# A change to a kernel

A Trainium2 kernel in Tile. Each change is traced through the code before it is run; then its result is given, and at the end why.

## The inputs

From the reference program:

~~~python
D_MODEL = 1024
BATCH = 1
SEQ = 256
DEPTH = 2
N_MEM = 256
HEAD_DIM = 64
ROPE_THETA = 500000.0
ROPE_FRACTION = 4
RMS_EPS = 1e-6
NEG_INF = -1e30
TINY = 1e-20
DSA_HEADS = 8
DSA_IDX_HEADS = 8
DSA_IDX_DIM = 32
DSA_TOPK = 256
DSA_QBLOCK = 128
MOBA_HEADS = 8
MOBA_BLOCK = 256
MOBA_TOPK = 3
MOBA_QBLOCK = 32
NSA_HEADS = 16
NSA_GROUPS = 4
NSA_CMP_LEN = 32
NSA_CMP_STRIDE = 16
NSA_SEL_LEN = 64
NSA_SEL_TOPK = 16
NSA_WINDOW = 512
NSA_QBLOCK = 32
NSA_FORCE = 1e4
MEM_HEADS = 4
MEM_HEAD_DIM = 128
D_FF = ((8 * D_MODEL + 3 * 256 - 1) // (3 * 256)) * 256
AB_SIZES = (DSA_HEADS * HEAD_DIM, HEAD_DIM, HEAD_DIM, DSA_IDX_HEADS * DSA_IDX_DIM, DSA_IDX_DIM, DSA_IDX_HEADS, MOBA_HEADS * HEAD_DIM, MOBA_HEADS * HEAD_DIM, MOBA_HEADS * HEAD_DIM)
AB_WIDTH = sum(AB_SIZES)
AB_MIX_WIDTH = (DSA_HEADS + MOBA_HEADS) * HEAD_DIM
C_SIZES = (NSA_HEADS * HEAD_DIM,) + (NSA_GROUPS * HEAD_DIM,) * 6 + (NSA_HEADS * 3,)
C_WIDTH = sum(C_SIZES)
C_MIX_WIDTH = NSA_HEADS * HEAD_DIM
def setup_inputs(seed=0):
    out = dict(first_inputs(seed))
    for name, value in second_inputs(seed + 1).items():
        if name != "x":
            out[name + "_2"] = value
    return out
def setup_inputs(seed=0):
    import zlib
    import numpy as np
    out = dict(_drawn_inputs(seed))
    spreads = {}
    factors = {'norm_mem': 8.0,
     'norm_mem_src': 8.0,
     'dsa_q_norm': 8.0,
     'dsa_k_norm': 8.0,
     'moba_q_norm': 8.0,
     'moba_k_norm': 6.549,
     'nsa_q_norm': 8.0,
     'nsa_kcmp_norm': 8.0,
     'nsa_ksel_norm': 8.0,
     'nsa_kwin_norm': 8.0,
     'nsa_cmp_pos_k': 8.0,
     'mem_q_norm': 8.0,
     'mem_k_norm': 8.0,
     'norm1_g_2': 3.481,
     'pool_scale_2': 8.0,
     'conv_b_2': 14.545,
     'rg_b_r_2': 44.74,
     'rg_b_i_2': 64.0,
     'norm2_g_2': 12.571,
     'router_group_b_2': 28.091,
     'router_expert_b_2': 44.747,
     'norm_f_g_2': 8.164}
    for name, (base, spread) in spreads.items():
        noise = np.random.default_rng([zlib.crc32(name.encode()), seed]).standard_normal(out[name].shape)
        drawn = base * np.exp(spread * noise) if base else spread * noise
        out[name] = jnp.asarray(drawn.astype(out[name].dtype))
    for name, factor in factors.items():
        out[name] = (out[name] * factor).astype(out[name].dtype)
    return out
~~~

## The kernel

This version passes the check below. Parts that the changes do not touch are left out, as marked.

~~~python
import numpy as np
from contextlib import ExitStack
import concourse.bass as bass
import concourse.tile as tile
from concourse import mybir
FT = mybir.dt.float32
FR = mybir.dt.float32r
BF = mybir.dt.bfloat16
I32 = mybir.dt.int32
AF = mybir.ActivationFunctionType
OP = mybir.AluOpType
AX = mybir.AxisListType
# ... lines 13 to 40 left out
class Kern:
# ... lines 42 to 85 left out
    def _split(self, j, half):
        key, want = self.plan[j]
        if not want:
            if half:
                self.spl[j] = self.rawt.pop(j)
# ... lines 91 to 100 left out
        else:
            self.spl[j][0].t.append(hi)
            self.spl[j][1].t.append(lo)
            self.rawt.pop(j)
    def wget(self, name, idx, r0, nk, c0, n, split=True):
        key = (name, tuple(idx), r0, nk, c0, n)
        if self.dry:
            self.order.append((key, split))
# ... lines 109 to 114 left out
        return self.spl.pop(i)
# ... lines 116 to 150 left out
    def tick(self, us=0.0):
        self.clk += us
        while self.defer and self.defer[0][0] <= self.clk:
            self.defer.pop(0)[1]()
# ... lines 155 to 160 left out
    def flush(self):
        while self.defer:
            due, fn = self.defer.pop(0)
# ... lines 164 to 167 left out
    def fill(self, us):
        end = self.clk + us
        while self.clk < end and self.fillers:
# ... lines 171 to 173 left out
            except StopIteration:
                self.fillers.pop(0)
# ... lines 176 to 178 left out
    def run(self, gen):
        for c in gen:
            self.tick(c)
# ... lines 182 to 195 left out
    def norm_tok(self, xf, outs=None):
# ... lines 197 to 200 left out
        for t in range(2):
# ... lines 202 to 214 left out
            xs.append(o)
# ... lines 216 to 252 left out
    def first_proj(self, xs, hname, specs, epi):
        w = []
        for name, idx, c0, n in specs:
            nk = 8 if n <= 256 else 4
            w.append([(k, self.wget(name, idx, k * 128, nk, c0, n)) for k in range(0, KT, nk)])
# ... lines 258 to 275 left out
    def outp(self, y, xh, xl, name, idx, r0, nk, start, stop, ts=(0, 1), hold=None):
        if hold:
            wh, wl = hold[0]
        else:
            wh, wl = self.wget(name, idx, r0, nk, 0, D)
            if hold is not None:
                hold.append((wh, wl))
# ... lines 283 to 535 left out
    def out_filler(self, name, y, OTh, OTl):
# ... lines 537 to 540 left out
        def add(c):
            self.fillers.append(gen(c, (0, 1) if c < 2 else (0,)))
# ... lines 543 to 545 left out
    def mixer_ab(self):
# ... lines 547 to 595 left out
        F = self.fillers
        F.append(self.proj_x(xT, "ab_w_in", (0,), 0, 512, qk_epi("qa", None, lambda d: self.stack_q(d, 8, lambda h: qaT[:, h:h + 4]))))
        F.append(self.proj_x(xT, "ab_w_in", (0,), 936, 512, qk_epi("qb", None, lambda d: self.stack_q(d, 8, lambda h: qbT[:, h:h + 4]))))
        F.append(self.proj_x(xT, "ab_w_in", (0,), 1448, 512, qk_epi("kb", self.kg["kb"], lambda d: self.stack_k(d, 8, lambda j: kbT[:, j]))))
        F.append(self.proj_x(xT, "ab_w_in", (0,), 1960, 512, v_epi(vb, "vb")))
        self.fill(6.0)
        idx_T()
        self.mem_T(0)
# ... lines 604 to 627 left out
                nc.vector.match_replace(out=work[t], in_to_replace=m8, in_values=work[t], imm_value=SENT)
            self.fill(1.3)
        nc.vector.tensor_scalar(work[1], work[1], SENT, None, op0=OP.is_equal)
        nc.vector.scalar_tensor_tensor(work[0], work[0], SENT, self.diag01, op0=OP.is_equal, op1=OP.mult)
        for t in range(2):
            nc.vector.tensor_scalar(selb[t], work[t], -1.0, -NEG, op0=OP.add, op1=OP.mult)
        K = self
        y = []
        self.need("vb")
        OTh = self.xt.tile([128, 8, S], FR, tag="xth", name="OTh")
        OTl = self.xt.tile([128, 8, S], FR, tag="xtl", name="OTl")
        class Unit:
            def __init__(u, h):
                u.h = h
                u.p, u.e = h // 2, h % 2
            def s(u):
                dsa = u.h < 8
                if dsa:
                    K.need("qa")
                    q, k = qaT[:, u.h, :], kaT[:, :, 0, :]
                else:
                    K.need("qb")
                    K.need("kb")
                    q, k = qbT[:, u.h - 8, :], kbT[:, :, u.h - 8, :]
                b = K.bank("S")
                if dsa:
                    K.mm(b[:, 0:128], K.identb, selb[0], True, False)
                    K.mm(b[:, 128:384], K.identb, selb[1], False, False)
                else:
                    K.mm(b[:, 0:128], K.identb, K.diagb, True, False)
                    K.mm(b[:, 256:384], K.identb, K.diagb, False, False)
                for j in range(2):
                    K.mm(b[:, 0:128], q[:, 0:128], k[:, j, 0:128], False, j == 1)
                for j in range(2):
                    K.mm(b[:, 128:384], q[:, 128:256], k[:, j, :], False, j == 1)
                K.tick(0.6)
                u.nm = K.sm.tile([128, 2], FT, tag="nm", name="nm", bufs=4)
                u.sm = K.sm.tile([128, 2], FT, tag="se", name="se", bufs=4)
                u.P = at.tile([128, 384], FT, tag="P", name="P", bufs=3)
                for t, sl in ((0, slice(0, 128)), (1, slice(128, 384))):
                    nc.vector.tensor_reduce(u.nm[:, t:t + 1], b[:, sl], axis=AX.X, op=OP.max, negate=True)
                for t, sl in ((0, slice(0, 128)), (1, slice(128, 384))):
                    nc.scalar.activation(u.P[:, sl], b[:, sl], AF.Exp, bias=u.nm[:, t:t + 1], accum_out=u.sm[:, t:t + 1])
            def a2(u):
                nc.vector.reciprocal(u.sm, u.sm)
                for t, sl in ((0, slice(0, 128)), (1, slice(128, 384))):
                    nc.vector.tensor_scalar(u.P[:, sl], u.P[:, sl], u.sm[:, t:t + 1], None, op0=OP.mult)
            def b(u):
                b = K.bank("PT")
                for i in range(3):
                    nc.tensor.transpose(b[:, i * 128:(i + 1) * 128], u.P[:, i * 128:(i + 1) * 128], K.ident)
                K.tick(0.33)
                u.PT = at.tile([128, 384], FT, tag="PT", name="PT", bufs=4)
                if u.e:
                    nc.vector.tensor_copy(u.PT, b[:, :384])
                else:
                    nc.scalar.activation(u.PT, b[:, :384], AF.Copy)
            def c(u):
                if not u.e:
                    u0[0] = u
                    return
                O = K.bank("O")
                for k in range(2):
                    for w in (u0[0], u):
                        es = slice(64 * w.e, 64 * w.e + 64)
                        if w.h < 8:
                            v = kvi[:, k, 64:128]
                        else:
                            K.need("vb")
                            v = vb[:, k, (w.h - 8) * 64:(w.h - 7) * 64]
                        if k == 0:
                            K.mm(O[es, 0:256], v, w.PT[:, 0:256], True, False)
                        else:
                            K.mm(O[es, 128:256], v, w.PT[:, 256:384], False, True)
                K.tick(0.75)
                nc.scalar.activation(OTh[:, u.p, :], O[:, :256], AF.Copy)
                nc.vector.tensor_tensor(OTl[:, u.p, :], O[:, :256], OTh[:, u.p, :], op=OP.subtract)
                if u.p % 2:
                    if not y:
                        K.need("vb")
# ... lines 708 to 718 stand in the diff
        kcD = at.tile([128, 4, 2, 16], FT, name="kcD")
        vcS = at.tile([16, 4, 64], FT, name="vcS")
        w2 = at.tile([64, 2, 64], FT, name="w2")
        posT = at.tile([128, 2, 32], FT, tag="PC", name="posT", bufs=2)
        cmpb = at.tile([128, 2, 2, 15], BF, name="cmpb")
        valid = at.tile([128, 2], FT, name="valid")
        ip = at.tile([128, 2, 2, 15], I32, name="ip")
        nc.gpsimd.iota(ip, pattern=[[-128, 2], [0, 2], [16, 15]], base=31, channel_multiplier=-1)
        nc.vector.tensor_scalar(cmpb, ip, 0.0, NEG, op0=OP.is_gt, op1=OP.mult)
        nc.vector.tensor_scalar(valid, ip[:, :, 0, 0], 0.0, None, op0=OP.is_le)
        nc.vector.memset(kcD, 0.0)
        for r in range(2):
            rs = slice(64 * r, 64 * r + 64)
            nc.scalar.dma_start(posT[rs], self.a["cmp_pos"])
        nc.scalar.dma_start(w2, self.a["cmp_w2"])
        qrT = at.tile([128, 16, S], FR, name="qrT")
        kswT = at.tile([128, 2, 4, 2, S], FR, name="kswT")
        vs = at.tile([128, 2, 256], FT, name="vs")
        vw = at.tile([128, 2, 256], FT, name="vw")
        kwt = at.tile([128, 2, 256], FT, tag="P", name="kwt", bufs=3)
        gts = at.tile([128, 2, 48], FT, name="gts")
        cT = [self.wk.tile([128, XW], FR, tag="xs", name="cT", bufs=3) for _ in range(2)]
        def kv_epi(t, b):
            self.stack_q([b], 8, lambda h: cT[h // 4][:, :4 * S].rearrange("p (g n) -> p g n", g=4), (t,), 2.5)
        def cmp_gen(j):
            wh, wl = self.wget("cmp_w1", (j,), 0, 32, 0, 64)
            hb = self.bank("hid")
            for l in range(32):
                rhs = cT[j][:, l:l + 79 * 16 + 1:16]
                self.mm(hb[:64, :80], wh[:, l, :], rhs, l == 0, False)
                self.mm(hb[:64, :80], wl[:, l, :], rhs, False, l == 31)
                if l % 8 == 7:
                    yield 1.0
            hc = at.tile([64, 1], FT, tag="hc", name="hc", bufs=2)
            nc.vector.tensor_copy(hc, hb[:64, 64:65])
            hs = at.tile([64, 64], FT, tag="hs", name="hs", bufs=2)
            nc.scalar.activation(hs, hb[:64, :64], AF.Silu, bias=hc)
            def second():
                ob = self.bank("c2")
                for g in range(4):
                    self.mm(ob[:15, g * 64:(g + 1) * 64], hs[:, g * 16:g * 16 + 15], w2[:, j, :], True, True)
                ov = ob[:15, :256].rearrange("p (g d) -> p g d", g=4)
                if j:
                    nc.scalar.activation(vcS[:15], ov, AF.Copy)
                    done.add("vc")
                    return
                kn = at.tile([16, 4, 2, 64], FT, tag="PC", name="kn", bufs=2)
                nc.scalar.activation(kn[:15, :, 0, :], ov, AF.Copy)
                sq = at.tile([16, 4, 64], FT, tag="PC", name="ksq", bufs=2)
                ss = at.tile([16, 4], FT, name="kss")
                v = kn[:15, :, 0, :]
                nc.vector.tensor_tensor(sq[:15], v, v, op=OP.mult)
                nc.vector.tensor_reduce(ss[:15], sq[:15], axis=AX.X, op=OP.add)
                nc.gpsimd.tensor_scalar(ss[:15], ss[:15], 1.0 / 64, EPS, op0=OP.mult, op1=OP.add)
                nc.gpsimd.tensor_tensor(ss[:15], ss[:15], self.mhalf[:15, :4], op=OP.pow)
                nc.vector.tensor_tensor(v, v, ss[:15, :, None].to_broadcast([15, 4, 64]), op=OP.mult)
                nc.vector.tensor_tensor(v, v, self.kg["kc"][:15, None, :].to_broadcast([15, 4, 64]), op=OP.mult)
                nc.vector.tensor_copy(kn[:15, :, 1, :], v)
                def T():
                    b = self.bank("kcT")
                    for g in range(4):
                        nc.tensor.transpose(b[:, g * 16:g * 16 + 15], kn[:15, g].rearrange("p r d -> p (r d)"), self.ident[:15, :15])
                    bv = b[:, :64].rearrange("p (g n) -> p g n", g=4)
                    for r in range(2):
                        rs = slice(64 * r, 64 * r + 64)
                        nc.vector.tensor_copy(kcD[rs, :, r, :15], bv[rs, :, :15])
                    done.add("kc")
                self.later(4.0, T)
            self.later(1.5, second)
        def k_norm_T(srcs, br, name):
            d = [self.wk.tile([128, 256], FT, tag="kn", name="knt", bufs=4) for t in range(2)]
            self.head_norm(srcs, 4, 64, self.kg[name], d)
            self.rope(d, 4, 64, name)
            def T():
                self.stack_k(d, 4, lambda j: kswT[:, j, :, br, :])
                done.add(name)
            self.later(6.0, T)
        def ks_epi(banks):
            k_norm_T([b[:, :256] for b in banks], 0, "ks")
        def v1_epi(banks):
# ... lines 799 to 833 left out
        self.run(self.proj_x(xT, "nsa_w_in", (0,), 0, 512, q_epi(0)))
        self.run(cmp_gen(0))
        self.run(cmp_gen(1))
        self.run(self.proj_x(xT, "nsa_w_in", (0,), 1536, 256, ks_epi, nk=8))
        self.run(self.proj_x(xT, "nsa_w_in", (0,), 1792, 448, v1_epi))
        self.run(self.proj_x(xT, "nsa_w_in", (0,), 2240, 368, v2_epi))
        F.append(self.proj_x(xT, "nsa_w_in", (0,), 512, 512, q_epi(1)))
# ... lines 841 to 872 left out
                    for e in range(2):
                        c = e * 256 + t * 128
                        nc.tensor.transpose(b[:15, c:c + 128], u.P[:, 2 * t + e, :], K.ident)
                K.tick(0.44)
                PCs[u.p] = at.tile([16, 2, S], FT, tag="PC", name="PC", bufs=2)
                nc.scalar.activation(PCs[u.p][:15], b[:15].rearrange("p (e n) -> p e n", e=2), AF.Copy)
            def c(u):
                pass
        class Unit:
            def __init__(u, h, t):
                u.h, u.t = h, t
                u.p, u.e, u.g = h // 2, h % 2, h // 4
            def s(u):
                K.need("ks")
                K.need("kw")
                t = u.t
                N = 256 if t else 128
                u.N = N
                b = K.bank("S")
                bv = b[:, :2 * N].rearrange("p (r n) -> p r n", r=2)
                K.mm(bv[:, :, N - 128:], K.identb, K.diagb[:, None, :].to_broadcast([128, 2, 128]), True, False)
                for j in range(2):
                    K.mm(bv, qrT[:, u.h, t * 128:(t + 1) * 128], kswT[:, j, u.g, :, 0:N], False, j == 1)
                K.tick(0.55 if t else 0.33)
                u.nm = K.sm.tile([128, 2], FT, tag="nm", name="nm", bufs=4)
                u.sm = K.sm.tile([128, 2], FT, tag="se", name="se", bufs=4)
                u.P = at.tile([128, 2, 256], FT, tag="P", name="P", bufs=3)
                nc.vector.tensor_reduce(u.nm, bv, axis=AX.X, op=OP.max, negate=True)
                for r in range(2):
                    nc.scalar.activation(u.P[:, r, :N], bv[:, r, :], AF.Exp, bias=u.nm[:, r:r + 1], accum_out=u.sm[:, r:r + 1])
            def a2(u):
                nc.vector.reciprocal(u.sm, u.sm)
                nc.vector.tensor_tensor(u.sm, u.sm, gts[:, u.t, 3 * u.h + 1:3 * u.h + 3], op=OP.mult)
                for r, eng in enumerate((nc.vector, nc.gpsimd)):
                    eng.tensor_scalar(u.P[:, r, :u.N], u.P[:, r, :u.N], u.sm[:, r:r + 1], None, op0=OP.mult)
            def b(u):
                if u.t == 0:
                    PTs[u.h] = K.wk.tile([128, XW], FT, tag="xs", name="PT", bufs=3)[:, :768].rearrange("p (r n) -> p r n", r=2)
                pt = PTs[u.h]
                b = K.bank("PT")
                nk = u.N // 128
                for r in range(2):
                    for k in range(nk):
                        c = r * u.N + k * 128
                        nc.tensor.transpose(b[:, c:c + 128], u.P[:, r, k * 128:(k + 1) * 128], K.ident)
                K.tick(0.22 * nk)
                bv = b[:, :2 * u.N].rearrange("p (r n) -> p r n", r=2)
                if u.t == 0:
                    nc.scalar.activation(pt[:, :, 0:128], bv, AF.Copy)
                else:
                    nc.scalar.activation(pt[:, 0, 128:384], bv[:, 0, :], AF.Copy)
                    nc.vector.tensor_copy(pt[:, 1, 128:384], bv[:, 1, :])
            def c(u):
                if not (u.e and u.t):
                    return
                K.need("v")
                K.need("vc")
                pt, pc = (PTs.pop(u.h - 1), PTs.pop(u.h)), PCs.pop(u.p)
                O = K.bank("O")
                gs = slice(u.g * 64, u.g * 64 + 64)
                es = [slice(0, 64), slice(64, 128)]
                for e in range(2):
                    K.mm(O[es[e], 0:256], vcS[:15, u.g, :], pc[:15, e, :], True, False)
                for k in range(2):
                    for r, v in enumerate((vs, vw)):
                        for e in range(2):
                            if k == 0:
                                K.mm(O[es[e], 0:256], v[:, 0, gs], pt[e][:, r, 0:256], False, False)
                            else:
                                K.mm(O[es[e], 128:256], v[:, 1, gs], pt[e][:, r, 256:384], False, r == 1)
                K.tick(2.0)
                nc.scalar.activation(OTh[:, u.p, :], O[:, :256], AF.Copy)
                nc.vector.tensor_tensor(OTl[:, u.p, :], O[:, :256], OTh[:, u.p, :], op=OP.subtract)
                if u.p % 2:
                    if not y:
                        y.append(K.new_y())
                    out_fill(u.p // 2)
        units = []
        for p in range(8):
            units.append(Cmp(p))
# ... lines 953 to 961 stand in the diff
                self.fill(0.5)
            elif self.defer:
                self.flush()
            else:
                raise RuntimeError(name)
    def rep(self, ap, n, w):
        return ap[:, None, :].to_broadcast([128, n, w])
    def mem_T(self, i):
        V = self.nc.vector
        ms = []
        for t in range(2):
            m = self.wk.tile([128, XW], FT, tag="xs", name="memx", bufs=3)
            self.nc.sync.dma_start(m[:, :D], self.a["mem"][0][t * 128:(t + 1) * 128, :])
            V.memset(m[:, D:D + 1], 0.032)
            ms.append(m)
        self.memT = self.split_T(self.norm_tok(ms, ms), f"m{i}")
    def mem_gain(self, i):
        gk = self.tp.tile([128, 128], FT, name=f"mgk{i}")
        self.nc.vector.scalar_tensor_tensor(gk, self.hp[:, 512 + 128 * i:640 + 128 * i], 128.0 ** -0.5,
                                            self.hp[:, 768 + 128 * i:896 + 128 * i], op0=OP.mult, op1=OP.mult)
        return gk
    def mem_kv(self, i):
        nc, mp, V = self.nc, self.mp, self.nc.vector
        kmT = mp.tile([128, 4, S], FT, tag="kmT", name="kmT", bufs=1)
        vm = mp.tile([128, 2, 512], FT, tag="vm", name="vm", bufs=1)
        self.kv = (kmT, vm)
        gk = self.mgk[i]
        hi, lo = self.memT
        def piece(c):
            wh, wl = self.wget("mem_w_kv", (i,), 0, 8, 256 * c, 256)
            b = self.bank("kv")
            for t in range(2):
                ts_ = slice(t * 128, (t + 1) * 128)
                for k in range(8):
                    self.mm3(b[:, t * 256:(t + 1) * 256], hi[:, k, ts_], lo[:, k, ts_], wh[:, k, :], wl[:, k, :], k == 0, k == 7)
                    if k % 4 == 3:
                        yield 1.3
            bs = [b[:, t * 256:(t + 1) * 256] for t in range(2)]
            if c >= 2:
                nc.scalar.activation(vm[:, :, 256 * (c - 2):256 * (c - 1)], b.rearrange("p (t n) -> p t n", t=2), AF.Copy)
                self.done.add(f"mkv{i}{c}")
                return
            d = [self.wk.tile([128, 256], FT, tag="kn", name="mkt", bufs=4) for t in range(2)]
            self.head_norm(bs, 2, 128, gk, d)
            def T():
                b = self.bank("kmT")
                for h in range(2):
                    for t in range(2):
                        o = h * 256 + t * 128
                        nc.tensor.transpose(b[:, o:o + 128], d[t][:, h * 128:(h + 1) * 128], self.ident)
                self.evac(kmT[:, 2 * c:2 * c + 2, :], b.rearrange("p (h n) -> p h n", h=2))
                self.done.add(f"mkv{i}{c}")
            self.later(4.0, T)
        return [piece(c) for c in range(4)]
    def mem_attn(self, i):
        nc, at, K = self.nc, self.at, self
        xs = self.norm_tok(self.xr)
        qT = at.tile([128, 4, S], FT, tag="qmT", name="qmT", bufs=1)
        def q_epi(t, b):
            d = at.tile([128, 512], FT, tag="mq", name="mq", bufs=2)
            self.head_norm([b], 4, 128, None, [d])
            def T():
                b = self.bank("tT")
                for k in range(4):
                    nc.tensor.transpose(b[:, k * 128:(k + 1) * 128], d[:, k * 128:(k + 1) * 128], self.ident)
                self.evac(qT[:, :, t * 128:(t + 1) * 128], b.rearrange("p (k n) -> p k n", k=4))
# ... lines 1028 to 1033 stand in the diff
        y = []
        OTh = at.tile([128, 4, S], FR, tag="mOh", name="mOh", bufs=1)
        OTl = at.tile([128, 4, S], FR, tag="mOl", name="mOl", bufs=1)
        hold = [[], []]
        class Unit:
            def __init__(u, h, t):
                u.h, u.t = h, t
            def s(u):
                K.need(f"mq{i}{u.t}")
                b = K.bank("S")
                K.mm(b[:, :256], qT[:, u.h, u.t * 128:(u.t + 1) * 128], kmT[:, u.h, :], True, True)
                K.tick(0.45)
                u.nm = K.sm.tile([128, 2], FT, tag="nm", name="nm", bufs=4)
                u.sm = K.sm.tile([128, 2], FT, tag="se", name="se", bufs=4)
                u.P = at.tile([128, 256], FT, tag="mP", name="mP", bufs=4)
                nc.vector.tensor_reduce(u.nm[:, :1], b[:, :256], axis=AX.X, op=OP.max, negate=True)
                nc.scalar.activation(u.P, b[:, :256], AF.Exp, bias=u.nm[:, :1], accum_out=u.sm[:, :1])
            def a2(u):
                nc.vector.reciprocal(u.sm[:, :1], u.sm[:, :1])
                nc.vector.tensor_scalar(u.P, u.P, u.sm[:, :1], None, op0=OP.mult)
            def b(u):
                b = K.bank("PT")
                for k in range(2):
                    nc.tensor.transpose(b[:, k * 128:(k + 1) * 128], u.P[:, k * 128:(k + 1) * 128], K.ident)
                K.tick(0.22)
                u.PT = at.tile([128, 256], FT, tag="mPT", name="mPT", bufs=4)
                K.evac(u.PT, b[:, :256])
            def c(u):
                ts_ = slice(u.t * 128, (u.t + 1) * 128)
                O = K.bank("O")
                for k in range(2):
                    K.mm(O[:, :128], vm[:, k, u.h * 128:(u.h + 1) * 128], u.PT[:, k * 128:(k + 1) * 128], k == 0, k == 1)
                K.tick(0.45)
                nc.scalar.activation(OTh[:, u.h, ts_], O[:, :128], AF.Copy)
                nc.vector.tensor_tensor(OTl[:, u.h, ts_], O[:, :128], OTh[:, u.h, ts_], op=OP.subtract)
                if u.h % 2:
                    if not y:
                        y.append(K.new_y())
                    c = u.h // 2
                    K.fillers.append(K.outp(y[0], lambda k: OTh[:, 2 * c + k, :], lambda k: OTl[:, 2 * c + k, :],
                                            "mem_w_o", (i,), 256 * c, 2, c == 0, c == 1, (u.t,), hold[c]))
# ... lines 1075 to 1086 stand in the diff
        def first(t, b):
            sg = at.tile([128, S], FT, tag="fs", name="fs", bufs=2)
            nc.scalar.activation(sg, b[:, :256], AF.Silu)
            nc.vector.tensor_tensor(sg, sg, b[:, 256:], op=OP.mult)
            def T():
                b = self.bank("fT")
                for m in range(2):
                    nc.tensor.transpose(b[:, m * 128:(m + 1) * 128], sg[:, m * 128:(m + 1) * 128], self.ident)
                ts_ = slice(t * 128, (t + 1) * 128)
                bv = b[:, :256].rearrange("p (m n) -> p m n", m=2)
                nc.scalar.activation(hh0[:, :, ts_], bv, AF.Copy)
                nc.vector.tensor_tensor(hl0[:, :, ts_], bv, hh0[:, :, ts_], op=OP.subtract)
            self.later(2.5, T)
        xh, xl = self.first_proj(xs, "hf", [("ffn_w_in", (i,), 0, 256), ("ffn_w_in", (i,), DFF, 256)], first)
        y = self.new_y()
        NG = DFF // 256
        prev = (0, hh0, hl0)
        for j in range(1, NG):
            if True:
                bs = [self.bank("gu"), self.bank("gu")]
                for q in range(2):
                    wh, wl = self.wget("ffn_w_in", (i,), 0, 8, q * DFF + j * 256, 256)
                    for m in range(2):
                        o = bs[m][:, q * 256:(q + 1) * 256]
                        ms = slice(m * 128, (m + 1) * 128)
                        for k in range(8):
                            self.mm3(o, wh[:, k, ms], wl[:, k, ms], xh[:, k, :], xl[:, k, :], k == 0, k == 7)
                        self.tick(2.6)
                hh = at.tile([128, 2, S], FR, tag="fh", name="fh", bufs=2)
                hl = at.tile([128, 2, S], FR, tag="fl", name="fl", bufs=2)
                for m in range(2):
                    sg = at.tile([128, S], FT, tag="fs", name="fs", bufs=2)
                    nc.scalar.activation(sg, bs[m][:, :256], AF.Silu)
                    nc.vector.tensor_tensor(sg, sg, bs[m][:, 256:], op=OP.mult)
                    nc.scalar.activation(hh[:, m, :], sg, AF.Copy)
                    nc.vector.tensor_tensor(hl[:, m, :], sg, hh[:, m, :], op=OP.subtract)
                cur = (j, hh, hl)
            if j == NG - 1:
                two = (prev, cur)
                hold = [[], []]
                for t in range(2):
                    for c, (pj, ph, pl) in enumerate(two):
                        self.run(self.outp(y, lambda k: ph[:, k, :], lambda k: pl[:, k, :], "ffn_w_out", (i,), 256 * pj, 2,
                                           False, c == 1, (t,), hold[c]))
            elif prev is not None:
                pj, ph, pl = prev
                self.run(self.outp(y, lambda k: ph[:, k, :], lambda k: pl[:, k, :], "ffn_w_out", (i,), 256 * pj, 2,
# ... lines 1134 to 1139 stand in the diff
        xh, xl = self.split_T(xs, "hz")
        r_ = at.tile([128, 8, S], FT, tag="r", name="r_")
        T_ = at.tile([128, 8, S], FT, tag="T", name="T_")
        pv = at.tile([128, 9, 8], FT, name="pv")
        nc.sync.dma_start(pv, self.a["chan_params"])
        pw = at.tile([128, 4, 128], FT, name="pw")
        nc.sync.dma_start(pw, self.a["pool_w_t"])
        rw = at.tile([128, 2, 8, 64], FT, name="rw")
        nc.sync.dma_start(rw, self.a["rg_w_t"])
        sp = at.tile([128, 4, 8], FT, name="sp")
        s0, s1, s2, s3 = (sp[:, i, :] for i in range(4))
        lam = pv[:, 7, :]
        V = nc.vector
        V.tensor_scalar(s0, lam, -1.0, None, op0=OP.mult)
        V.tensor_tensor(s1, s0, lam, op=OP.min)
        nc.scalar.activation(s1, s1, AF.Exp)
        V.tensor_scalar(s2, s1, 2.0, None, op0=OP.add)
        V.reciprocal(s2, s2)
        V.tensor_tensor(s1, s1, s2, op=OP.mult)
        V.tensor_tensor(s2, s1, s1, op=OP.mult)
        V.memset(s3, 1.0 / 17)
        for c in (15, 13, 11, 9, 7, 5, 3, 1):
            V.tensor_tensor(s3, s3, s2, op=OP.mult)
            V.tensor_scalar(s3, s3, 1.0 / c, None, op0=OP.add)
        V.tensor_tensor(s3, s3, s1, op=OP.mult)
        V.tensor_scalar(s0, s0, 0.0, None, op0=OP.max)
        V.scalar_tensor_tensor(s0, s3, 2.0, s0, op0=OP.mult, op1=OP.add)
        V.tensor_scalar(s1, s0, 8.0, None, op0=OP.mult)
        V.tensor_scalar(s2, s0, -8.0, None, op0=OP.mult)
        tpos, tneg = s1, s2
        ic = at.tile([128, 4, 16], FT, name="ic")
        nc.gpsimd.iota(ic, pattern=[[0, 4], [1, 16]], base=1, channel_multiplier=0, allow_small_or_imprecise_dtypes=True)
        for g in range(4):
            V.tensor_scalar(ic[:, g, :], ic[:, g, :], float(2 << g), None, op0=OP.min)
        V.reciprocal(ic, ic)
        def wst(name, c0, nk, epi, mh=None, ml=None, per=2):
            mh_, ml_ = (xh, xl) if mh is None else (mh, ml)
            wh, wl = self.wget(name, (0,), 0, nk, c0, per * 128)
            for q in range(per // 2):
                b = self.bank("z")
                for m in range(2):
                    ms = slice((2 * q + m) * 128, (2 * q + m + 1) * 128)
                    for k in range(nk):
                        self.mm3(b[:, m * 256:(m + 1) * 256], wh[:, k, ms], wl[:, k, ms], mh_[:, k, :], ml_[:, k, :],
                                 k == 0, k == nk - 1)
                    self.tick(0.325 * nk)
                epi(q, b)
        v2 = lambda b: b.rearrange("p (m n) -> p m n", m=2)
        xc = at.tile([128, 8, S], FT, tag="xc", name="xc")
        i_ = at.tile([128, 8, S], FT, tag="i", name="i_")
        ul = at.tile([128, 8, 3 + S], FT, tag="ul", name="ul")
        V.memset(ul[:, :, 0:3], 0.0)
        def conv(c):
            for m in (2 * c, 2 * c + 1):
                o = xc[:, m, :]
                V.tensor_scalar(o, ul[:, m, 0:S], pv[:, 0, m:m + 1], pv[:, 4, m:m + 1], op0=OP.mult, op1=OP.add)
                for j in range(1, 4):
                    V.scalar_tensor_tensor(o, ul[:, m, j:j + S], pv[:, j, m:m + 1], o, op0=OP.mult, op1=OP.add)
        def gates(c):
            for m in (2 * c, 2 * c + 1):
                b = self.bank("rg")
                for j in range(2):
                    for e in range(2):
                        es = slice(64 * e, 64 * e + 64)
                        self.mm(b[es, j * 256:(j + 1) * 256], rw[es, j, m, :], xc[es, m, :], True, True)
                self.tick(1.0)
                nc.scalar.activation(r_[:, m, :], b[:, :256], AF.Sigmoid, bias=pv[:, 5, m:m + 1])
                nc.scalar.activation(i_[:, m, :], b[:, 256:], AF.Sigmoid, bias=pv[:, 6, m:m + 1])
                nc.scalar.activation(T_[:, m, :], r_[:, m, :], AF.Tanh, scale=tpos[:, m:m + 1])
        for c in range(4):
            def epi(q, b, c=c):
                nc.scalar.activation(ul[:, 2 * c:2 * c + 2, 3:], v2(b), AF.Copy)
                conv(c)
            wst("w_in_2", 512 + 256 * c, 8, epi)
            if c:
                gates(c - 1)
        w4 = lambda t: t[:, :D].rearrange("p (g n) -> p g n", g=4)
        u = w4(wk.tile([128, XW], FT, tag="xs", name="pu", bufs=3))
        for c in range(2):
            def epi(q, b, c=c):
# ... lines 1220 to 1294 left out
        def out2(q, ts=(0, 1), hold=None):
            self.run(self.outp(y, lambda k: mh[:, 2 * q + k, :], lambda k: ml[:, 2 * q + k, :],
# ... lines 1297 to 1601 left out
def layout(inputs):
# ... lines 1603 to 1610 left out
    rows.append(np.concatenate([I["pool_scale_2"][0]] * 2))
# ... lines 1612 to 1633 left out
~~~

## The check

Each version is built for the chip and then run in the instruction-level simulator with its race detector on. The run must end, and the outputs must be finite and agree with the reference within bounds. A version can fail by a data race, a semaphore race, a deadlock, NaN or inf, wrong values, a read of memory that it has not written, or a refusal by the build. The simulator fills memory that was never written with NaN and refuses most reads of bytes that still belong to an earlier tile. Tile gives a tile its slot at its first write; tiles of one tag take their slots in the order in which the code first writes them, while other ready work may be reordered; a deadlock over slots is found when the kernel is built.

## Change 1, to the kernel above

~~~diff
--- before.py
+++ after.py
@@ -708,11 +708,13 @@
                         y.append(K.new_y())
                     out_fill(u.p // 2)
         out_fill = self.out_filler("ab_w_out", y, OTh, OTl)
-        F += self.mem_kv(0)
+        pieces = self.mem_kv(0)
+        F += pieces[:3]
         u0 = [None]
         self.pipe([Unit(h) for h in range(16)])
         self.fill_all()
         self.resid(y[0])
+        self.run(pieces[3])
     def mixer_nsa(self):
         nc, at, K, F, done = self.nc, self.at, self, self.fillers, self.done
         xs = self.norm_tok(self.xr)
@@ -953,9 +955,11 @@
             for e in range(2):
                 units += [Unit(2 * p + e, 0), Unit(2 * p + e, 1)]
         out_fill = self.out_filler("nsa_w_out", y, OTh, OTl)
+        F.append(self.kv_late[1])
         self.pipe(units, 0.26, 0.26)
         self.fill_all()
         self.resid(y[0])
+        self.run(self.kv_late[2])
     def need(self, name):
         while name not in self.done:
             if self.fillers:
@@ -1028,6 +1032,9 @@
                 self.done.add(f"mq{i}{t}")
             self.later(5.0, T)
         self.first_proj(xs, "hm", [("mem_w_q", (i,), 0, 512)], q_epi)
+        if i == 0:
+            self.mem_T(1)
+            pieces = self.mem_kv(1)
         for c in range(4):
             self.need(f"mkv{i}{c}")
         kmT, vm = self.kv
@@ -1075,12 +1082,11 @@
         self.pipe([Unit(h, t) for t in range(2) for h in range(4)])
         self.fill_all()
         self.resid(y[0])
+        if i == 0:
+            self.run(pieces[0])
+            self.kv_late = pieces[1:]
     def ffn(self, i):
         nc, at = self.nc, self.at
-        if i == 0:
-            self.mem_T(1)
-            for p in self.mem_kv(1):
-                self.run(p)
         xs = self.norm_tok(self.xr)
         hh0 = at.tile([128, 2, S], FR, tag="fh", name="fh", bufs=2)
         hl0 = at.tile([128, 2, S], FR, tag="fl", name="fl", bufs=2)
@@ -1134,6 +1140,8 @@
                                    pj == 0, False))
             prev = cur
         self.resid(y)
+        if i == 0:
+            self.run(self.kv_late[0])
     def block2(self):
         nc, at, wk = self.nc, self.at, self.wk
         xs = self.norm_tok(self.xr)
~~~

### Trace

1. Hunks in order.
- `mixer_ab`: `mem_kv(0)` pieces 0 to 2 stay fillers; piece 3 runs after `self.resid(y[0])`. Touches `vm[:, :, 256:512]`, bank "kv", `self.memT`.
- `mixer_nsa`: `kv_late[1]` becomes a filler before the pipe; `kv_late[2]` runs after `resid`. Touches `vm` of layer 1, bank "kv", `wget` order.
- `mem_attn`, after `first_proj`: for `i == 0`, `mem_T(1)` and `mem_kv(1)` are called. Touches tag "xs" (bufs 3), `self.memT`, tags "kmT" and "vm" (bufs 1), `self.kv`.
- `mem_attn`, end: `pieces[0]` runs; `kv_late = pieces[1:]`.
- `ffn`, start: `mem_T(1)` and the four pieces removed.
- `ffn`, end: `kv_late[0]` runs for `i == 0`.

2. Layer 0, piece 3. It writes `vm[:, :, 256:512]` through `nc.scalar.activation` and adds "mkv03". It reads `hi, lo = self.memT`, bound when `mem_kv(0)` was called. Is any reader of `vm` issued earlier? The readers are in `mem_attn(0)`, behind `self.need(f"mkv{i}{c}")`, which comes after `mixer_ab` returns. The write precedes them. Pieces 0 and 1 finish through `self.later(4.0, T)`, and `need` flushes deferred work, so "mkv00" and "mkv01" arrive. Closed.

3. Index map of layer 1's pieces. `kv_late = pieces[1:]`, so `kv_late[0]` is c=1 (end of `ffn(0)`), `kv_late[1]` is c=2 (filler in `mixer_nsa`), `kv_late[2]` is c=3 (end of `mixer_nsa`), and c=0 runs at the end of `mem_attn(0)`. Each piece runs once. With the order AB mixer, `mem_attn(0)`, `ffn(0)`, NSA mixer, `mem_attn(1)`, all four precede `need("mkv1c")`. The driver is left out; the use of `kv_late` in `mixer_nsa` implies that order. Coverage of the four pieces is complete.

4. The name `self.kv`. `mem_kv` is a plain function: its only `yield` lies inside the nested `piece`. Its body therefore runs at the call, including
`kmT = mp.tile([128, 4, S], FT, tag="kmT", name="kmT", bufs=1)`,
`vm = mp.tile([128, 2, 512], FT, tag="vm", name="vm", bufs=1)`,
`self.kv = (kmT, vm)`.
After the change `mem_attn(0)` reads:
`pieces = self.mem_kv(1)`, then the `need` loop, then `kmT, vm = self.kv`.
Which tiles does line `kmT, vm = self.kv` bind for `i == 0`? The call three lines above has already replaced `self.kv` with the layer 1 tiles. The `need` loop tests "mkv00" to "mkv03", which refer to the layer 0 tiles and are satisfied. Before the change `mem_kv(1)` was called in `ffn(0)`, after this binding and after the attention. Now layer 0's attention holds layer 1's `kmT` and `vm`.

5. Who writes those tiles before the first read? `piece(c)` for layer 1 is a generator; none advances until `self.run(pieces[0])`, after `self.pipe(...)`, `fill_all` and `resid`. The pieces are not in `self.fillers` during that pipe. Running the units by hand:
- Unit(h=0, t=0), `s`: `K.mm(b[:, :256], qT[:, 0, 0:128], kmT[:, 0, :], True, True)` reads 256 fp32 per partition of the new `kmT`; no writer has been issued.
- Unit(h=0, t=0), `c`: reads `vm[:, 0, 0:128]` and `vm[:, 1, 0:128]` of the new `vm`; its writer is c=2, in `mixer_nsa`.
- Unit(h=0, t=1), middle: `kmT[:, 0, :]` again, still unwritten.
- Unit(h=3, t=1), last: `kmT[:, 3, :]` and `vm[:, k, 384:512]`, written by c=1 and c=3, far later.
The first write of the new `kmT` is `self.evac(kmT[:, 0:2, :], ...)` in `T`, deferred 4.0 after piece 0, and it depends on nothing that makes it precede the read in program order. All eight units read tiles that have had no write under that name. The finding holds on every schedule.

6. What the bytes hold. Both tags have `bufs=1`, so the one slot of "kmT" (4 × 256 × 4 = 4096 bytes per partition) and the one slot of "vm" (2 × 512 × 4 = 4096 bytes) were filled by layer 0's tiles. If the new tile lands on that slot, the bytes are numerically the layer 0 keys and values, but they belong to an earlier tile, and the simulator refuses such a read. The layer 0 tiles now have no reader at all, so their release depends only on their writes, and the slot is free before the first unit. No slot cycle arises from these two tags: the new tile waits on nothing issued after the read. Tile gives a slot at the first write, and here the first access is a read; how the builder treats that, the Trainium skill does not say. The printed lines show a read without a prior write.

7. `mem_T(1)` moved into `mem_attn(0)`. It takes two tiles of tag "xs" (`bufs=3`) while `xs = self.norm_tok(self.xr)` is still recent. The readers of those `xs` tiles are in `first_proj`, issued before `mem_T(1)`, so the new `memx` DMA waits on earlier work only. `norm_tok` and the body of `first_proj` are left out. Overwriting `self.memT` is harmless to layer 0: its pieces bound `hi, lo` earlier and all have been issued by step 2.

8. Lifetime of layer 1's `memT`. `hi, lo` from `split_T(..., "m1")` are first written in `mem_attn(0)` and last read by c=3 at the end of `mixer_nsa`. They stay live through `ffn(0)` and the NSA mixer, which take `xh, xl`, `xT` and `OTh`/`OTl`. Could those share a tag with `memT` and run out of slots, giving a slot deadlock at build? `split_T` and the `bufs` of "xth"/"xtl" are left out, so this cannot be decided. Layer 0's `memT` likewise lives slightly longer, through piece 3.

9. Weights and banks. `wget` records its order in the dry pass (`self.order.append`), and the moved pieces call it in the same order in both passes. Pieces c=0 and c=1 run through `self.run`, with `head_norm` reading bank "kv" directly after the matmuls; the deferred `T` reads `d` (tag "kn", bufs 4) and takes a fresh bank. The filler c=2 holds bank "kv" across yields inside the NSA pipe; `bank` is left out. Within a bank, `t = 0` finishes k = 0..7 before `t = 1` starts, so the second group's clearing of the written-bits, which the Trainium skill's page "PSUM — Partial Sum Buffer" says leaves data alone, harms nothing. The removed block in `ffn` held no manual waits; its dependencies move with the pieces.

10. Weighing. The certain fault is steps 4 and 5: `self.kv` is rebound before `kmT, vm = self.kv`, so the first score matmul of `mem_attn(0)` reads a `kmT` tile with no write, on a slot holding layer 0's tile. It precedes any NaN or wrong value. A slot deadlock from the longer `memT` lifetime (step 8) would surface earlier, at build, but it rests on lines left out and is only possible. The forecast is a failure by a read of memory not written under that tile.

Verdict before the run: it reads memory that it has not written, or goes out of bounds (chance of passing: 4 in 100).

### Result

The version read memory that it had not written, or went out of bounds.

~~~text
RuntimeError: Attempt to read data for sbuf tensor kmT_2131 (id: 348) accessed memory that's potentially conflicting with
  - kmT_1086 (line 989, 
~~~

## Trying a fix

Steps 4 to 6 found it: `kmT_2131` is layer 1's tile, read by layer 0's attention while its bytes belong to `kmT_1086`, allocated at line 989; the rest is cut. Layer 0 must bind its pair before `mem_kv(1)` replaces `self.kv`; moving that call also covers `vm`.

~~~diff
--- before.py
+++ after.py
@@ -1035,5 +1035,4 @@
         if i == 0:
             self.mem_T(1)
-            pieces = self.mem_kv(1)
         for c in range(4):
             self.need(f"mkv{i}{c}")
@@ -1084,4 +1083,5 @@
         self.resid(y[0])
         if i == 0:
+            pieces = self.mem_kv(1)
             self.run(pieces[0])
             self.kv_late = pieces[1:]
~~~

Layer 0 now binds its own `kmT` and `vm`, and all its units are issued before layer 1's tiles are created. `self.memT` still holds the tiles of `mem_T(1)`, and the four pieces keep their places. The remaining risk is step 8's: those tiles stay live through `ffn(0)` and `mixer_nsa`, and the slot count is left out. A slot deadlock is possible, but a pass is likelier. Chance of passing: 72 in 100.

The patched version passed the check.

The run confirms the patch, which cures the fault: layer 0's attention reads its own `kmT` and `vm`, and no slot deadlock arises. It was not run on a chip. Only the early call of `mem_kv(1)` is given up; `mem_T(1)` and the four pieces keep their new places. The one pass covers them together, so no hunk is proven alone.

## Why change 1 failed

The rule comes from the code: calling a plain function that returns generators runs its own body at once, so `mem_kv` replaces `self.kv` before any piece writes. The passing kernel has the same binding line, `kmT, vm = self.kv`, protected because `mem_kv(1)` was called later, in `ffn`.

On a chip the slot likely holds layer 0's keys. Whether the reads would be ordered behind the writes of the earlier tile is not settled by the printed code (not run).

The trace in hindsight. Steps 4 and 5 decided it, and both hold.

The message settles step 6's doubt: the build accepted a tile read before any write, and the simulator refused the read against the earlier `kmT`. Step 8's possible slot deadlock did not arise; the patched version keeps `self.mem_T(1)` in the same place with the same long `memT` lifetime. Steps 3, 7, 8 and 9 rested partly on left-out lines: the driver order, `norm_tok`, `first_proj`, `split_T` and `bank`.

To carry over. When a call that returns generators is moved, check what its own body does at the call, here new tiles and `self.kv = ...`, and which tile each later reader of that attribute then binds. A check such as `need` guards only the tiles whose writers add the name that it tests.
